# A change to a kernel

A Trainium2 kernel in raw Bass. Each change is traced through the code before it is run; then its result is given, and at the end why.

## The inputs

From the reference program:

~~~python
D_MODEL = 1024
BATCH = 1
SEQ = 1024
DEPTH = 2
N_MIXERS = 4
BLOCK = 128
CONV_K = 4
ROPE_THETA = 10000.0
EPS = 1e-6
LN_EPS = 1e-5
DEEPNORM_ALPHA = (2 * DEPTH) ** 0.25
DEEPNORM_BETA = (8 * DEPTH) ** -0.25
GDN_HEADS = 8
GDN_DK = 128
GDN_DV = 128
GDN_CHUNK = 64
GDN_QK = GDN_HEADS * GDN_DK
GDN_V = GDN_HEADS * GDN_DV
GDN_CONV = 2 * GDN_QK + GDN_V
GDN_IN = GDN_CONV + GDN_V + 2 * GDN_HEADS
SWA_HEADS = 16
SWA_KV_HEADS = 2
SWA_HD = 64
SWA_WINDOW = 128
SWA_Q = SWA_HEADS * SWA_HD
SWA_KV = SWA_KV_HEADS * SWA_HD
SWA_IN = SWA_Q + 2 * SWA_KV + SWA_Q
FOX_HEADS = 16
FOX_HD = 64
FOX_W = FOX_HEADS * FOX_HD
FOX_IN = 4 * FOX_W + FOX_HEADS
MLSTM_HEADS = 8
MLSTM_DQK = 64
MLSTM_DV = 128
MLSTM_CHUNK = 64
MLSTM_QKW = MLSTM_HEADS * MLSTM_DQK
MLSTM_V = MLSTM_HEADS * MLSTM_DV
MLSTM_IN = 2 * MLSTM_QKW + 3 * MLSTM_V + 2 * MLSTM_HEADS
kernel_name = "hybrid_interleaved_gdn_swa_fox_mlstm"
~~~

The reference program's inputs, by name, type and shape:

~~~text
x: float32 [1, 1024, 1024]
a_w_in: float32 [1, 1024, 4112]
a_conv: float32 [1, 4, 3072]
a_a_log: float32 [1, 8]
a_dt_bias: float32 [1, 8]
a_norm_g: float32 [1, 128]
a_w_out: float32 [1, 1024, 1024]
b_w_in: float32 [1, 1024, 2304]
b_sinks: float32 [1, 16]
b_w_out: float32 [1, 1024, 1024]
c_w_in: float32 [0, 1024, 4112]
c_f_bias: float32 [0, 16]
c_q_norm: float32 [0, 64]
c_k_norm: float32 [0, 64]
c_w_out: float32 [0, 1024, 1024]
d_w_in: float32 [0, 1024, 4112]
d_conv: float32 [0, 4, 1024]
d_gate_bias: float32 [0, 16]
d_norm_g: float32 [0, 128]
d_w_out: float32 [0, 1024, 1024]
ln_g: float32 [2, 1024]
ln_b: float32 [2, 1024]
~~~

## The kernel

This version passes the check below. Parts that the changes do not touch are left out, as marked.

~~~python
from contextlib import ExitStack
import numpy as np
import concourse.bass as bass
from concourse import mybir
F32 = mybir.dt.float32
F32R = mybir.dt.float32r
ALU = mybir.AluOpType
ACT = mybir.ActivationFunctionType
P = 128
SEQ = 1024
DM = 1024
NT = SEQ // P
NK = DM // P
HALF = 512
ALPHA = float(4 ** 0.25)
# ... lines 16 to 18 left out
GH = 8
CONV_K = 4
QKV_TILES = 3 * GH
TILES = QKV_TILES + GH
# ... lines 23 to 25 left out
SH = 16
HD = 64
# ... lines 28 to 30 left out
UNITS = SH // 4 * NT
WR = 10
SLICES = 3 * NK
PASSES = 3
GROUP = NK * PASSES
STEP = 3
AT_ROOTS, AT_SCALE, AT_OUT = 0.175, 0.185, 0.2
AT_TOKEN = (0.215, 0.25)
AT_MATRIX, AT_MATRIX_STEP = 0.29, 0.02
# ... lines 40 to 45 stand in the diff
    elif p < GH + 2:
        groups = list(range(QKV_GROUPS + GH * (p - GH), QKV_GROUPS + GH * (p - GH + 1)))
    else:
        groups = []
    last = 2 * TILES - 2
    events = []
    for i, g in enumerate(groups):
        t0 = GROUP * i
        for q in range(0, GROUP, STEP):
            events.append((t0 + q, 0, ("mm", g, q)))
        end = t0 + GROUP - 0.5
        events.append((end, 1, ("end", g, 0)))
        if g % 2 == 0 and g // 2 + 1 < TILES:
            events.append((t0 + 4, 1, ("weights", g // 2 + 1, 0)))
            if g // 2 + 2 < TILES:
                events.append((t0 + 16, 1, ("fetch", g // 2 + 2, 0)))
        if g % 2 == 0 and g // 2 + 1 < TILES:
            events.append((t0 + 9, 1, ("low", g // 2 + 1, 0)))
        for k in range(5 if g < QKV_GROUPS else 2):
            if g < last:
                events.append((end + 0.2 + k * 4.2, 2, ("piece", g, k)))
            elif k == 0:
                events.append((end + 0.2, 2, ("piece", g, k)))
    span = GROUP * max(len(groups), 1)
    slots = []
    if 0 <= p - 3 < GH or 0 <= p - 2 < GH:
# ... lines 72 to 77 stand in the diff
        slots += [(AT_TOKEN[i], ("T", i)) for i in range(2)]
        slots += [(AT_MATRIX + AT_MATRIX_STEP * c, ("M", c)) for c in range(NT + 1)]
    for r in (p - 3, p - 2):
        if 0 <= r < GH:
            blocks, inverse, scan, step = (AT_BLOCKS, AT_INVERSE, AT_SCAN, AT_SCAN_STEP) if r < GH - 1 else \
                                          (LAST_BLOCKS, LAST_INVERSE, LAST_SCAN, LAST_SCAN_STEP)
            items = [(blocks, ("X", 0))] + [(inverse + AT_INVERSE_STEP * i, ("L", i)) for i in range(4)]
            items += [(scan + step * (3 * c + i), ("ABC"[i], c)) for c in range(NT) for i in range(3)]
            shift = p - 2 - r
            slots += [(at - shift, (n, c, r)) for at, (n, c) in items if 0 <= at - shift < 1]
    for at, item in slots:
# ... lines 89 to 103 left out
def hybrid_trunk(nc, x, a_w_in, a_conv, a_a_log, a_dt_bias, a_norm_g, a_w_out, b_w_in, b_sinks, b_w_out,
# ... lines 105 to 107 left out
    w_out = [a_w_out[0], b_w_out[0]]
    blocks_in = nc.dram_tensor("blocks_in", [2, NT * 4, 32, 32], F32).ap()
    blocks_out = nc.dram_tensor("blocks_out", [2, NT * 4, 32, 32], F32).ap()
    ctx = ExitStack()
# ... lines 112 to 143 stand in the diff
        v_new = sbuf(st, "v_new", [P, P])
        decay = [sbuf(st, f"decay{i}", [P, P]) for i in range(2)]
        blocks = sbuf(st, "blocks", [32, 32, 32])
# ... lines 147 to 159 stand in the diff
        st.close()
        st = ExitStack()
        bT = sbuf(st, "bT", [P, NK, SEQ])
        st1 = ExitStack()
        kd = sbuf(st1, "kd", [P, 2, P + SEQ])
# ... lines 165 to 168 left out
        ws_raw = sbuf(stp, "ws_raw", [P, 2, HALF])
        ws_hi = sbuf(stp, "ws_hi", [P, WR, HALF], F32R)
        ws_lo = sbuf(stp, "ws_lo", [P, WR, HALF], F32R)
        cosr = sbuf(stp, "cosr", [P, NT, HD])
        sinr = sbuf(stp, "sinr", [P, NT, HD])
        rot = sbuf(stp, "rot", [P, 2, HALF])
        qr = sbuf(stp, "qr", [P, 2, HALF])
        stp.close()
        stz = ExitStack()
# ... lines 178 to 202 stand in the diff
        s_small = sem("s_small")
        s_xtr = sem("s_xtr")
        s_xhi = sem("s_xhi")
        s_xlo = sem("s_xlo")
# ... lines 207 to 211 left out
        s_group = sem("s_group")
# ... lines 213 to 223 left out
        s_zt = sem("s_zt")
        s_gated = sem("s_gated")
# ... lines 226 to 228 left out
        s_tr = sem("s_tr")
# ... lines 230 to 257 left out
        s_av = sem("s_av")
# ... lines 259 to 267 left out
        L = []
# ... lines 269 to 274 left out
            L[i]["wr"] = [sem(f"l{i}_wr{j}") for j in range(2)]
# ... lines 276 to 288 left out
        z_group = sem("z_group")
# ... lines 290 to 299 left out
        s_pv = sem("s_pv")
        s_ob = sem("s_ob")
        s_bg = sem("s_bg")
# ... lines 303 to 315 left out
        def _(sp):
            for t in range(NT):
                sp.dma_start(tok[:, t, :], x[0, t * P:(t + 1) * P, :]).then_inc(s_x[t], 16)
            sp.dma_start(bias2[:, 0, :], a_dt_bias[0].partition_broadcast(P)).then_inc(s_small, 16)
            sp.dma_start(bias2[:, 1, :], a_a_log[0].partition_broadcast(P)).then_inc(s_small, 16)
            sp.dma_start(norm_g[:, :], a_norm_g[0].rearrange("(p a) -> p a", a=1)).then_inc(s_small, 16)
            for i, buf in enumerate((qT[0], kT[0], qT[1])):
                sp.dma_start(buf[0:CONV_K, :], a_conv[0][:, DM * i:DM * (i + 1)]).then_inc(s_small, 16)
            for h in range(GH):
                sp.wait_ge(s_m, NT * (h + 1))
                for b in range(4):
                    sp.dma_start(blocks_in[h % 2].rearrange("(c b) j i -> b j c i", b=4)[b],
                                 nT[h % 2][32 * b:32 * b + 32, :, 32 * b:32 * b + 32]).then_inc(s_pin, 16)
                sp.wait_ge(s_pin, 64 * (h + 1))
                sp.dma_start(blocks[:, :, :], blocks_in[h % 2]).then_inc(s_pb, 16)
                sp.wait_ge(s_inv, h + 1)
                sp.dma_start(blocks_out[h % 2], blocks[:, :, :]).then_inc(s_pout, 16)
                sp.wait_ge(s_pout, 16 * (h + 1))
                if h:
                    sp.wait_ge(s_y, NT * h)
                else:
                    sp.wait_ge(s_const, 12)
                for b in range(4):
                    sp.dma_start(xT[32 * b:32 * b + 32, :, 32 * b:32 * b + 32],
# ... lines 340 to 350 stand in the diff
                sp.wait_ge(s["olo"], NK)
                sp.dma_start(lng[:, :], ln_g[i].partition_broadcast(P)).then_inc(s["params"], 16)
                sp.dma_start(lnb[:, :], ln_b[i].partition_broadcast(P)).then_inc(s["params"], 16)
                for t in range(NT):
                    if i == 0:
                        if t >= 2:
                            sp.wait_ge(s["yev"], 2 * (t - 1))
                        sp.dma_start(xres[:, t % 2, :], x[0, t * P:(t + 1) * P, :]).then_inc(s["x"][t % 2], 16)
                    else:
                        sp.wait_ge(s["ln"], t + 1)
                        sp.dma_start(out[0, t * P:(t + 1) * P, :], yr[:, t % 2, :]).then_inc(s["o"][t % 2], 16)
            out_stage(0)
            if stop == 0:
                sp.wait_ge(L[0]["ln"], NT)
                sp.dma_start(out[0].rearrange("(t p) n -> p t n", p=P), tok[:, :, :]).then_inc(s_out, 16)
                sp.wait_ge(s_out, 16)
                return
            sp.wait_ge(L[0]["xlo"], 2 * NT)
            sp.dma_start(cosr[:, :, :], rope_cos.rearrange("(t p) d -> p t d", p=P)).then_inc(q_small, 16)
            sp.dma_start(sinr[:, :, :], rope_sin.rearrange("(t p) d -> p t d", p=P)).then_inc(q_small, 16)
            sp.dma_start(sinks[:, :], b_sinks[0].partition_broadcast(P)).then_inc(q_small, 16)
            for n in range(SLICES):
                if n >= 2:
                    sp.wait_ge(q_lo, n - 1)
                bl, k = n // NK, n % NK
                c0, w = ((DM, 256), (0, HALF), (HALF, HALF))[bl]
                sp.dma_start(ws_raw[:, n % 2, 0:w], wb[k * P:(k + 1) * P, c0:c0 + w]).then_inc(q_raw[n % 2], 16)
            sp.wait_ge(q_tev, 3 * NT)
            for j in range(NK):
                if j:
                    sp.wait_ge(z_los, j)
                sp.dma_start(z_raw[:, :, :], wb_tiles[:, :, SWA_Z0 + P * j:SWA_Z0 + P * (j + 1)]).then_inc(z_rawd, 16)
            out_stage(1)
            for j in range(2):
                sp.wait_ge(L[1]["o"][j], 16 * NT // 2)
# ... lines 386 to 431 left out
        def _(pe):
            pe.wait_ge(s_const, 8)
            for t in range(NT):
                pe.wait_ge(s_x[t], 16)
                for b in range(2):
# ... lines 437 to 439 left out
                    for k in range(4):
                        mm = pe.transpose(ps[:, 4 + n % 4, k * P:(k + 1) * P],
# ... lines 442 to 444 left out
            for w in range(QKV_TILES):
                buf = (qT[0], kT[0], qT[1])[w // 8]
                mm = pe.transpose(ps[:, 2, CONV_K * w:CONV_K * (w + 1)], buf[0:CONV_K, (w % 8) * P:(w % 8 + 1) * P],
# ... lines 448 to 450 left out
            def project(g, q):
# ... lines 452 to 457 left out
                for i in range(q, q + STEP):
                    k, j = i // PASSES, i % PASSES
                    lhs = (w_hi, w_hi, w_lo)[j][w % 2]
                    rhs = (act_hi, act_lo, act_hi)[j]
                    mm = pe.matmul(ps[:, g % 2, :], lhs[:, k, :], rhs[:, k, HALF * b:HALF * (b + 1)],
# ... lines 463 to 469 left out
            for c in range(NT):
                mm = pe.transpose(ps[:, 3, 16 * c:16 * (c + 1)], gates[:, c * P:(c + 1) * P], ident[0:16, 0:16])
# ... lines 472 to 477 left out
            def token_major(h, i):
# ... lines 479 to 488 left out
                for bank, src in ((6, qT[h % 3]), (7, kT[h % 3]), (5, vT)):
                    for c in range(4):
                        mm = pe.transpose(ps[:, bank, c * P:(c + 1) * P],
                                          src[:, (4 * i + c) * P:(4 * i + c + 1) * P], ident[:, :])
                mm.then_inc(s_tr, 1)
            def scores(h, c):
# ... lines 495 to 504 left out
                cut = slice(c * P, (c + 1) * P)
# ... lines 506 to 508 left out
            def level(h, i):
# ... lines 510 to 521 left out
                for c in range(NT):
                    if i == 0:
                        for a in (0, 64):
                            b = a + 32
                            mm = pe.matmul(ps[b:b + 32, 6, 32 * c:32 * c + 32], n[a:a + 32, c, b:b + 32],
                                           xr[a:a + 32, c, 0:32], start=True, stop=True)
                    elif i == 1:
                        for a in (0, 64):
                            b = a + 32
                            mm = pe.matmul(ps[a:a + 32, 7, 32 * c:32 * c + 32], uT[b:b + 32, c, 0:32],
                                           xT[b:b + 32, c, b:b + 32], start=True, stop=True)
                        mm = pe.matmul(ps[32:64, 7, 32 * c:32 * c + 32], xT[32:64, c, 32:64], uT[32:64, c, 0:32],
                                       start=True, stop=True)
                    elif i == 2:
                        mm = pe.matmul(ps[64:128, 6, 64 * c:64 * c + 64], n[0:64, c, 64:128], xr[0:64, c, 0:64],
                                       start=True, stop=True)
                    else:
                        mm = pe.matmul(ps[0:64, 7, 64 * c:64 * c + 64], uT[64:128, c, 0:64], xT[64:128, c, 64:128],
                                       start=True, stop=True)
                mm.then_inc(s_lv, 1)
            def with_state(h, c):
                if c == 0:
                    return
                cut = slice(c * P, (c + 1) * P)
# ... lines 546 to 562 left out
            def update(h, c):
# ... lines 564 to 569 left out
                pe.matmul(ps[:, 2, P:2 * P], aT[h % 2][:, c, :], v_new[:, :], start=True, stop=True)\
                  .then_inc(s_av, 1)
            def transpose_out(h):
                pe.wait_ge(s_oscaled, h + 1)
                pe.wait_ge(s_m, NT * min(h + 2, GH))
                for b in range(2):
                    for c in range(4):
                        mm = pe.transpose(ps[:, 5 + b, c * P:(c + 1) * P], o_tok[:, 4 * b + c, :], ident[:, :])
                    mm.then_inc(s_ot, 1)
            for p, events in enumerate(PLANS):
                for kind, a, b in events:
# ... lines 581 to 588 left out
                    elif kind == "L":
                        level(b, a)
                    elif kind == "A":
                        with_state(b, a)
                    elif kind == "B":
                        solve(b, a)
                    elif kind == "C":
                        update(b, a)
            def out_stage(i):
                s = L[i]
                def turn(t):
                    pe.wait_ge(s["ln"], t + 1)
                    for b in range(2):
# ... lines 602 to 629 stand in the diff
            if stop == 0:
                return
            pe.wait_ge(L[0]["xlo"], 2 * NT)
            def project_tokens(n):
                bl, t = n // NT, n % NT
                w = (256, HALF, HALF)[bl]
                if n >= 2:
                    pe.wait_ge(q_rope, n - 1)
                for k in range(NK):
                    sl = bl * NK + k
                    if t == 0:
                        pe.wait_ge(q_lo, sl + 1)
                    for j in range(PASSES):
                        lhs = (act_hi, act_hi, act_lo)[j]
                        rhs = (ws_hi, ws_lo, ws_hi)[j]
                        mm = pe.matmul(ps[:, n % 2, 0:w], lhs[:, k, t * P:(t + 1) * P], rhs[:, sl % WR, 0:w],
                                       start=(k == 0 and j == 0), stop=(k == NK - 1 and j == PASSES - 1))
                mm.then_inc(q_group, 1)
            def turn_tokens(n):
# ... lines 649 to 651 left out
                for c in range(2 if n < NT else 4):
                    mm = pe.transpose(ps[:, 2 + n % 2, c * P:(c + 1) * P], qr[:, n % 2, c * P:(c + 1) * P], ident[:, :])
                mm.then_inc(q_tr, 1)
# ... lines 655 to 661 left out
            def logits(u):
# ... lines 663 to 665 left out
                for i in range(4):
                    r = 64 * (i % 2)
                    mm = pe.matmul(ps[:, 2 + i % 2, 256 * (i // 2):256 * (i // 2 + 1)],
                                   bT[r:r + 64, 2 * jj + i // 2, n * P:(n + 1) * P],
                                   kd[r:r + 64, jj // 2, n * P:(n + 2) * P], start=True, stop=True)
                mm.then_inc(s_s, 1)
            def project_gate(u):
# ... lines 673 to 678 left out
                for i in range(12 * (u % 2), 12 * (u % 2) + 12):
                    k, q = i // PASSES, i % PASSES
                    lhs = (z_hi, z_hi, z_lo)[q][j % 2]
                    rhs = (act_hi, act_lo, act_hi)[q]
                    mm = pe.matmul(ps[:, g % 2, :], lhs[:, k, :], rhs[:, k, HALF * b:HALF * (b + 1)],
# ... lines 684 to 686 left out
            def turn_probs(u):
                pe.wait_ge(s_norm, u + 1)
                for w, done in ((0, s_pe0), (1, s_pe1)):
                    if u >= 1:
                        pe.wait_ge(done, u)
                    for i in range(4):
                        mm = pe.transpose(ps[:, 4 + w, i * P:(i + 1) * P], logit[:, u % 2, i, w * P:(w + 1) * P],
                                          ident[:, :])
                    mm.then_inc(s_pt, 1)
            def values(u):
# ... lines 697 to 702 left out
                for e in range(2):
                    for w in range(2):
                        mm = pe.matmul(ps[64 * e:64 * e + 64, 6 + u % 2, 0:256].rearrange("p (a q) -> p a q", a=2),
# ... lines 706 to 718 left out
        def _(act):
# ... lines 720 to 759 left out
            def evacuate(g):
                b = g % 2
                act.wait_ge(s_group, g + 3)
                if g >= QKV_GROUPS:
# ... lines 764 to 767 left out
                    act.activation(th[:, :], ps[:, b, :], ACT.Tanh, scale=0.5).then_inc(s_zth, 1)
# ... lines 769 to 776 left out
                act.activation(xs[:, b, CONV_K - 1:], ps[:, b, :], ACT.Copy).then_inc(s_evac, 1)
            def gate_tanh(g):
# ... lines 779 to 781 left out
                act.activation(th[:, :], conv[:, :], ACT.Tanh).then_inc(s_th, 1)
            def token_major(h, i):
                act.wait_ge(s_tr, 2 * h + i + 1)
                if h >= 2:
                    act.wait_ge(s_av, NT * (h - 1))
# ... lines 787 to 792 left out
                act.activation(v_tok[h % 2][:, 4 * i:4 * i + 4, :],
                               ps[:, 5, :].rearrange("p (c q) -> p c q", c=4), ACT.Copy).then_inc(s_tev, 1)
                act.wait_ge(s_kd, 2 * h + i + 1)
                for q in range(4):
# ... lines 797 to 799 left out
                    act.activation(sq_junk[:, 1, :], ps[:, 7, q * P:(q + 1) * P], ACT.Square,
                                         accum_out=sc["ssk"][:, h, c:c + 1]).then_inc(s_sk, 1)
            def squares(h, c):
                act.wait_ge(s_o, NT * h + c + 1)
                if NT * h + c >= 2:
# ... lines 805 to 814 stand in the diff
                        gate_tanh(a)
                    elif kind == "weights":
                        high(a)
                    elif kind == "fetch":
                        fetch(a)
                    elif kind == "T":
                        token_major(h, a)
                    elif kind == "OF":
# ... lines 823 to 825 left out
                        if o + 1 < GH:
# ... lines 827 to 837 left out
                    elif kind == "L" and a == 0:
                        act.wait_ge(s_lv, 4 * r + 1)
                        src = ps[:, 6, 0:256].rearrange("p (c j) -> p c j", c=NT)
                        act.activation(uT[32:64, :, 0:32], src[32:64], ACT.Copy)
                        act.activation(uT[96:128, :, 0:32], src[96:128], ACT.Copy).then_inc(s_ut, 1)
                    elif kind == "L" and a == 2:
                        act.wait_ge(s_lv, 4 * r + 3)
                        act.activation(uT[64:128, :, :], ps[64:128, 6, :].rearrange("p (c j) -> p c j", c=NT),
                                       ACT.Copy).then_inc(s_ut, 1)
                    elif kind == "A" and a >= 1:
                        act.wait_ge(s_qs, 7 * r + a)
                        act.activation(q_state[:, :], ps[:, 3, 0:P], ACT.Copy, scale=sc["exp"][:, r, a:a + 1])\
                           .then_inc(s_oq, 1)
                        squares(r, a - 1)
                    elif kind == "B":
                        act.wait_ge(s_y, NT * r + a + 1)
                        act.activation(v_new[:, :], ps[:, 3, P:2 * P], ACT.Copy, scale=sc["cj"][:, r, a:a + 1])\
                           .then_inc(s_vnew, 1)
                    elif kind == "C" and a == NT - 1:
# ... lines 857 to 883 stand in the diff
                    act.activation(mv[:, t % 2, 3:4], mv[:, t % 2, 2:3], ACT.Sqrt).then_inc(s["sqrt"], 1)
                    if i == 0 and t >= 1:
                        high_x(t - 1)
# ... lines 887 to 891 left out
            act.wait_ge(L[0]["xlo"], 2 * NT)
            def high_slice(n):
                w = 256 if n < NK else HALF
                act.wait_ge(q_raw[n % 2], 16 * (n // 2 + 1))
                if n >= WR:
                    act.wait_ge(q_group, NT * ((n - WR) // NK + 1))
                act.activation(ws_hi[:, n % WR, 0:w], ws_raw[:, n % 2, 0:w], ACT.Copy).then_inc(q_hi, 1)
# ... lines 899 to 914 left out
            def high_gate(j):
                act.wait_ge(z_rawd, 16 * (j + 1))
                if j >= 2:
                    act.wait_ge(z_group, 2 * (j - 1))
                act.activation(z_hi[j % 2][:, :, :], z_raw[:, :, :], ACT.Copy).then_inc(z_his, 1)
            high_gate(0)
            for u in range(UNITS + 2):
# ... lines 922 to 927 left out
                if 1 <= u <= UNITS:
                    v = u - 1
                    act.wait_ge(s_pt, 2 * v + 1)
                    if v >= 2:
                        act.wait_ge(s_pv, v - 1)
                    act.activation(prob[:, v % 2, 0], ps[:, 4, :].rearrange("p (i q) -> p i q", i=4), ACT.Copy)\
                       .then_inc(s_pe0, 1)
                if u < UNITS and u % 2:
                    g = u // 2
                    act.wait_ge(z_group, g + 1)
                    if g:
                        act.wait_ge(z_t, g)
# ... lines 940 to 945 stand in the diff
            own = Link(dve, s_dve)
            def low(w):
                dve.wait_ge(s_whi, w + 2)
                dve.tensor_tensor(w_lo[w % 2][:, :, :], w_raw[:, :, :], w_hi[w % 2][:, :, :].bitcast(F32),
                                  ALU.subtract).then_inc(s_wlo, 1)
            low(-1)
            for n in range(2 * NT):
                dve.wait_ge(s_xhi, n + 1)
                t, b = n // 2, n % 2
                cut = (slice(None), slice(4 * b, 4 * b + 4), slice(t * P, (t + 1) * P))
                dve.tensor_tensor(act_lo[cut], ps[:, 4 + n % 4, :].rearrange("p (k q) -> p k q", k=4),
                                  act_hi[cut].bitcast(F32), ALU.subtract).then_inc(s_xlo, 1)
# ... lines 958 to 966 left out
            dve.tensor_scalar(gt[:, 0], lg[:, 0:GH, :], -1.0, 80.0, ALU.mult, ALU.min).then_inc(s_gd, 1)
# ... lines 968 to 985 left out
            dve.tensor_tensor(gt[:, 1], gt[:, 0], sc["gc"][:, :, :], ALU.subtract).then_inc(s_gd, 1)
# ... lines 987 to 989 left out
            def piece(g, k):
# ... lines 991 to 1024 left out
                else:
                    dve.wait_ge(s_th, g + 1)
                    kind = w % 3
                    if kind == 2:
                        if h >= 1:
                            dve.wait_ge(s_tr, 2 * h)
# ... lines 1031 to 1049 left out
            def exponents(h, c):
# ... lines 1051 to 1053 left out
                dve.scalar_tensor_tensor(decay[c % 2][:, :], ps[:, 7, 0:P], sc["gc"][:, h, c:c + 1], causal[:, :],
                                         ALU.subtract, ALU.min).then_inc(s_dp, 1)
            def matrices(h, c):
                dve.wait_ge(s_dt, NT * h + c + 1)
                dve.wait_ge(s_kk, NT * h + c + 1)
                bank = 5 + c % 2
                if c == 0:
                    own.wait()
                own.next(dve.scalar_tensor_tensor(nT[h % 2][:, c, :], ps[:, bank, 0:P], sc["ncj"][:, h, c:c + 1],
# ... lines 1063 to 1072 stand in the diff
                        low(a)
                    elif kind == "OF":
                        if o >= 0:
                            dve.wait_ge(s_sso, NT * (o + 1))
                            dve.scalar_tensor_tensor(sc["sso"][:, o, :], sc["sso"][:, o, :], 1.0 / P,
                                                     sc["aq"][:, o, :], ALU.mult, ALU.add).then_inc(s_of, 1)
                    elif kind == "T":
                        dve.wait_ge(s_tr, 2 * h + a + 1)
                        if h >= 2:
                            dve.wait_ge(s_av, NT * (h - 1))
                        dve.tensor_tensor(k_dec[h % 2][:, 4 * a:4 * a + 4, :],
# ... lines 1084 to 1114 left out
                    elif kind == "L" and a == 1:
                        dve.wait_ge(s_lv, 4 * r + 2)
                        src = ps[:, 7, 0:256].rearrange("p (c j) -> p c j", c=NT)
                        dve.tensor_copy(xT[0:32, :, 32:64], src[0:32])
                        dve.tensor_copy(xT[64:96, :, 96:128], src[64:96])
                        dve.tensor_copy(xr[32:64, :, 0:32], src[32:64]).then_inc(s_xl, 1)
# ... lines 1121 to 1124 left out
                    elif kind == "A" and a >= 1:
# ... lines 1126 to 1128 left out
                        dve.scalar_tensor_tensor(resid[:, :], ps[:, 2, 0:P], sc["nexp"][:, r, a:a + 1],
                                                 v_tok[r % 2][:, a, :], ALU.mult, ALU.add).then_inc(s_resid, 1)
                    elif kind == "C":
# ... lines 1132 to 1139 left out
                        dve.wait_ge(s_av, NT * r + a + 1)
                        if a == 0:
                            dve.tensor_copy(o_tok[:, 0, :], ps[:, 2, P:2 * P]).then_inc(s_o, 1)
                        else:
                            dve.wait_ge(s_oq, 7 * r + a)
                            dve.tensor_tensor(o_tok[:, a, :], ps[:, 2, P:2 * P], q_state[:, :], ALU.add)\
# ... lines 1146 to 1166 stand in the diff
                    q = t % 2
                    dve.wait_ge(s["y"], t + 1)
                    if i == 0:
                        dve.wait_ge(s["x"][q], 16 * (t // 2 + 1))
                    elif t >= 2:
                        dve.wait_ge(s["o"][q], 16 * (t // 2))
                    if t:
                        dve.wait_ge(s["ln"], t)
                    x_old = xres[:, q, :] if i == 0 else tok[:, t, :]
                    for half in range(2):
                        cut = slice(HALF * half, HALF * (half + 1))
                        dve.scalar_tensor_tensor(yr[:, q, cut], x_old[:, cut], ALPHA, ps[:, 2 * q + half, :],
                                                 ALU.mult, ALU.add).then_inc(s["yev"], 1)
                    for half in range(2):
                        dve.wait_ge(s["yev"], 2 * t + half + 1)
                        own.next(dve.bn_stats(stats[:, q, half, :], yr[:, q, HALF * half:HALF * (half + 1)]))
                    own.wait()
                    own.next(dve.bn_aggr(mv[:, q, 0:2], stats[:, q, :, :].rearrange("p a b -> p (a b)")))
                    own.wait()
                    dve.tensor_scalar(mv[:, q, 2:3], mv[:, q, 1:2], LN_EPS, None, ALU.add).then_inc(s["st"], 1)
# ... lines 1187 to 1189 left out
                    own.next(dve.tensor_scalar(yr[:, q, :], yr[:, q, :], mv[:, q, 0:1], mv[:, q, 3:4],
                                               ALU.subtract, ALU.mult))
                    own.wait()
                    own.next(dve.tensor_tensor(yr[:, q, :], yr[:, q, :], lng[:, :], ALU.mult))
                    own.wait()
                    dst = tok[:, t, :] if i == 0 else yr[:, q, :]
                    dve.tensor_tensor(dst, yr[:, q, :], lnb[:, :], ALU.add).then_inc(s["ln"], 1)
# ... lines 1197 to 1204 left out
            def low_slice(n):
                w = 256 if n < NK else HALF
                dve.wait_ge(q_hi, n + 1)
                dve.tensor_tensor(ws_lo[:, n % WR, 0:w], ws_raw[:, n % 2, 0:w], ws_hi[:, n % WR, 0:w].bitcast(F32),
                                  ALU.subtract).then_inc(q_lo, 1)
# ... lines 1210 to 1212 left out
            for n in range(3 * NT):
# ... lines 1214 to 1222 left out
                src = ps[:, n % 2, 0:w].rearrange("p (h d) -> p h d", h=heads)
# ... lines 1224 to 1249 left out
            for u in range(UNITS + 2):
                if u < UNITS:
# ... lines 1252 to 1269 left out
                    dve.tensor_tensor(sm["off"][:, q, :], sinks[:, 4 * jj:4 * jj + 4], sm["max"][:, q, :],
                                      ALU.subtract).then_inc(s_neg, 1)
                if 1 <= u <= UNITS:
# ... lines 1273 to 1275 left out
                    if v >= 2:
                        dve.wait_ge(s_pv, v - 1)
# ... lines 1278 to 1294 left out
                if u >= 2:
                    v = u - 2
                    jj, n = v // NT, v % NT
                    dve.wait_ge(s_pv, v + 1)
                    dve.tensor_copy(bT[:, 2 * jj:2 * jj + 2, n * P:(n + 1) * P],
                                    ps[:, 6 + v % 2, 0:256].rearrange("p (a q) -> p a q", a=2)).then_inc(s_ob, 1)
                    if n == NT - 1:
                        dve.wait_ge(s_ob, v + 1)
                        dve.wait_ge(z_t, 4 * (jj + 1))
                        for i in range(2):
                            dve.scalar_tensor_tensor(bT[:, 2 * jj + i, :], zg[:, i, :], 0.5, bT[:, 2 * jj + i, :],
                                                     ALU.mult, ALU.mult).then_inc(s_bg, 1)
                if u < UNITS and u % 2:
                    g = u // 2
                    j, b = g // 2, g % 2
                    dve.wait_ge(z_th, g + 1)
                    if j >= 2:
                        dve.wait_ge(s_bg, 2 * (j // 2))
                    dve.scalar_tensor_tensor(zg[:, j % 2, HALF * b:HALF * (b + 1)], zt[:, :], 1.0, ps[:, g % 2, :],
# ... lines 1314 to 1319 stand in the diff
def rope_tables():
    half = HD // 2
    inv = np.float32(10000.0) ** (-np.arange(half, dtype=np.float32) / np.float32(half))
    ang = np.arange(SEQ, dtype=np.float32)[:, None] * inv[None, :]
    cos, sin = np.cos(ang), np.sin(ang)
    return (np.concatenate([cos, cos], axis=1).astype(np.float32),
            np.concatenate([-sin, sin], axis=1).astype(np.float32))
def kernel(**inputs):
# ... lines 1328 to 1331 left out
    named = [(n, np.ascontiguousarray(inputs[n])) for n in _INS] + [("rope_cos", cos), ("rope_sin", sin)]
# ... lines 1333 to 1340 left out
~~~

## The check

Each version is built for the chip and then run in the instruction-level simulator with its race detector on. The run must end, and the outputs must be finite and agree with the reference within bounds. A version can fail by a data race, a semaphore race, a deadlock, NaN or inf, wrong values, a read of memory that it has not written, or a refusal by the build. The simulator fills memory that was never written with NaN and refuses most reads of bytes that still belong to an earlier tile.

## Change 1, to the kernel above

~~~diff
--- before.py
+++ after.py
@@ -40,6 +40,7 @@
 AT_BLOCKS, AT_INVERSE, AT_INVERSE_STEP = 0.4, 0.465, 0.02
 AT_SCAN, AT_SCAN_STEP = 0.54, 0.026
 LAST_BLOCKS, LAST_INVERSE, LAST_SCAN, LAST_SCAN_STEP = 0.21, 0.23, 0.32, 0.028
+EARLY = (3, 6)
 def plan(p):
     if p < GH:
         groups = list(range(6 * p, 6 * p + 6))
@@ -72,6 +73,8 @@
         slots += [(AT_ROOTS, ("OF", 0))]
     if 0 <= p - 3 < GH:
         slots += [(AT_SCALE, ("OS", 0)), (AT_OUT, ("OT", 0))]
+    if p == GH + 2:
+        slots += [(0.1 + 0.2 * k, ("W", k)) for k in range(EARLY[0])]
     if 0 <= p - 2 < GH:
         slots += [(AT_SCALE, ("VS", 0))]
     if 0 <= p - 1 < GH:
@@ -112,32 +115,40 @@
     with ctx:
         def sem(name):
             return ctx.enter_context(nc.semaphore(name))
+        taken = [0]
         def sbuf(stack, name, shape, dt=F32):
+            taken[0] += 4 * int(np.prod(shape[1:]))
             return stack.enter_context(nc.sbuf_tensor(name, shape, dt))
         ps = ctx.enter_context(nc.psum_tensor("ps", [P, 8, HALF], F32))
         act_hi = sbuf(ctx, "act_hi", [P, NK, SEQ], F32R)
         act_lo = sbuf(ctx, "act_lo", [P, NK, SEQ], F32R)
         tok = sbuf(ctx, "tok", [P, NT, SEQ])
         ident = sbuf(ctx, "ident", [P, P])
+        taken[0] = 0
         st = ExitStack()
-        qT = [sbuf(st, f"qT{i}", [P, SEQ]) for i in range(3)]
-        kT = [sbuf(st, f"kT{i}", [P, SEQ]) for i in range(3)]
-        vT = sbuf(st, "vT", [P, SEQ])
-        k_dec = [sbuf(st, f"k_dec{i}", [P, NT, P]) for i in range(2)]
-        v_tok = [sbuf(st, f"v_tok{i}", [P, NT, P]) for i in range(2)]
-        aT = [sbuf(st, f"aT{i}", [P, NT, P]) for i in range(2)]
-        nT = [sbuf(st, f"nT{i}", [P, NT, P]) for i in range(2)]
+        qT, kT, k_dec, v_tok, aT, nT = [None] * 3, [None] * 3, [None] * 2, [None] * 2, [None] * 2, [None] * 2
+        def head_buffers(odd, spare):
+            for i in (1,) if odd else (0, 2):
+                qT[i] = sbuf(st, f"qT{i}", [P, SEQ])
+                kT[i] = sbuf(st, f"kT{i}", [P, SEQ])
+            nT[odd] = sbuf(st, f"nT{odd}", [P, NT, P])
+            if not spare:
+                late_buffers(odd)
+        def late_buffers(odd):
+            k_dec[odd] = sbuf(st, f"k_dec{odd}", [P, NT, P])
+            v_tok[odd] = sbuf(st, f"v_tok{odd}", [P, NT, P])
+            aT[odd] = sbuf(st, f"aT{odd}", [P, NT, P])
+        head_buffers(1, False)
         xT = sbuf(st, "xT", [P, NT, P])
         o_tok = sbuf(st, "o_tok", [P, NT, P])
         o_flat = o_tok[:, :, :].rearrange("p a b -> p (a b)")
         xr = o_flat[:, 0:NT * 64].rearrange("p (c j) -> p c j", c=NT)
         uT = o_flat[:, NT * 64:NT * 128].rearrange("p (c j) -> p c j", c=NT)
+        head_buffers(0, True)
         w_raw = sbuf(st, "w_raw", [P, NK, P])
         w_hi = [sbuf(st, f"w_hi{i}", [P, NK, P], F32R) for i in range(2)]
         w_lo = [sbuf(st, f"w_lo{i}", [P, NK, P], F32R) for i in range(2)]
-        xs = sbuf(st, "xs", [P, 2, HALF + CONV_K - 1])
         conv = sbuf(st, "conv", [P, HALF])
-        th = sbuf(st, "th", [P, HALF])
         state = sbuf(st, "state", [P, P])
         resid = sbuf(st, "resid", [P, P])
         q_state = sbuf(st, "q_state", [P, P])
@@ -147,13 +158,18 @@
         rank1 = sbuf(st, "rank1", [32, 256])
         tri = sbuf(st, "tri", [P, P])
         causal = sbuf(st, "causal", [P, P])
+        bias2 = sbuf(st, "bias2", [P, 2, GH])
+        convw = sbuf(st, "convw", [P, CONV_K, QKV_TILES])
+        sq_junk = sbuf(st, "sq_junk", [P, 2, P])
+        sso_junk = sbuf(st, "sso_junk", [P, 2, P])
         sc = {n: sbuf(st, "sc_" + n, [P, GH, NT]) for n in
               ("beta", "g", "gc", "exp", "nexp", "kdec", "elast", "ssk", "ssq", "cj", "ncj", "rk", "aq", "sso")}
-        bias2 = sbuf(st, "bias2", [P, 2, GH])
-        convw = sbuf(st, "convw", [P, CONV_K, QKV_TILES])
         norm_g = sbuf(st, "norm_g", [P, 1])
-        sq_junk = sbuf(st, "sq_junk", [P, 2, P])
-        sso_junk = sbuf(st, "sso_junk", [P, 2, P])
+        xs = sbuf(st, "xs", [P, 2, HALF + CONV_K - 1])
+        th = sbuf(st, "th", [P, HALF])
+        spare_at = taken[0]
+        vT = sbuf(st, "vT", [P, SEQ])
+        late_buffers(0)
         gates = vT[0:16, :]
         conv_rows = qT[0][0:CONV_K, :]
         gt = conv[:, :].rearrange("p (a h c) -> p a h c", a=8, h=GH)
@@ -178,25 +194,32 @@
         z_raw = sbuf(stz, "z_raw", [P, NK, P])
         z_hi = [sbuf(stz, f"z_hi{i}", [P, NK, P], F32R) for i in range(2)]
         z_lo = [sbuf(stz, f"z_lo{i}", [P, NK, P], F32R) for i in range(2)]
-        zg = sbuf(stz, "zg", [P, 2, SEQ])
         zt = sbuf(stz, "zt", [P, HALF])
         logit = sbuf(stz, "logit", [P, 2, 4, 2 * P])
         prob = sbuf(stz, "prob", [P, 2, 2, 4, P])
         sm = {n: sbuf(stz, "sm_" + n, [P, 2, 4]) for n in ("max", "neg", "sum", "off", "sink", "den", "rden")}
+        zg = sbuf(stz, "zg", [P, 2, SEQ])
         stz.close()
         st1.close()
         st.close()
+        taken[0] = 0
         st = ExitStack()
         lng = sbuf(st, "lng", [P, DM])
         lnb = sbuf(st, "lnb", [P, DM])
         xres = sbuf(st, "xres", [P, 2, DM])
         yr = sbuf(st, "yr", [P, 2, DM])
-        fill = sbuf(st, "fill", [P, 2 * DM])
         stats = sbuf(st, "stats", [P, 2, 2, 6])
         mv = sbuf(st, "mv", [P, 2, 4])
+        fill = sbuf(st, "fill", [P, (4 * NK * DM - taken[0]) // 4])
+        wo_hi, wo_lo = [None] * NK, [None] * NK
+        for k in range(1, NK):
+            wo_hi[k] = sbuf(st, f"wo_hi{k}", [P, DM], F32R)
+        for k in range(1, NK):
+            wo_lo[k] = sbuf(st, f"wo_lo{k}", [P, DM], F32R)
+        gap = sbuf(st, "gap", [P, (spare_at - taken[0]) // 4])
         wo_raw = sbuf(st, "wo_raw", [P, 2, DM])
-        wo_hi = sbuf(st, "wo_hi", [P, NK, DM], F32R)
-        wo_lo = sbuf(st, "wo_lo", [P, NK, DM], F32R)
+        wo_hi[0] = sbuf(st, "wo_hi0", [P, DM], F32R)
+        wo_lo[0] = sbuf(st, "wo_lo0", [P, DM], F32R)
         st.close()
         s_const = sem("s_const")
         s_x = [sem(f"s_x{t}") for t in range(NT)]
@@ -340,11 +363,10 @@
                                  blocks_out[h % 2].rearrange("(c b) j i -> b j c i", b=4)[b]).then_inc(s_xt, 16)
             def out_stage(i):
                 s = L[i]
-                if i == 0:
-                    sp.wait_ge(s_gated, 2 * GH)
-                else:
-                    sp.wait_ge(s_bg, NK)
                 for k in range(NK):
+                    if i == 0 and k < 2:
+                        sp.wait_ge(s_tr, 2 * GH)
+                        sp.wait_ge(s_av, NT * (GH - 1))
                     if k >= 2:
                         sp.wait_ge(s["wolo"], k - 1)
                     sp.dma_start(wo_raw[:, k % 2, :], w_out[i][k * P:(k + 1) * P, :]).then_inc(s["wr"][k % 2], 16)
@@ -602,28 +624,37 @@
                         n = 2 * t + b
                         if n >= 4:
                             pe.wait_ge(s["xlo"], n - 3)
+                        elif n >= 2:
+                            pe.wait_ge(s["yev"], 6)
                         for k in range(4):
-                            mm = pe.transpose(ps[:, 4 + n % 4, k * P:(k + 1) * P],
+                            mm = pe.transpose(ps[:, 4 + (n + 2) % 4, k * P:(k + 1) * P],
                                               tok[:, t, (4 * b + k) * P:(4 * b + k + 1) * P], ident[:, :])
                         mm.then_inc(s["xtr"], 1)
-                for t in range(NT):
-                    if t >= 2:
-                        pe.wait_ge(s["yev"], 2 * (t - 1))
-                    cut = slice(t * P, (t + 1) * P)
+                banks = (0, 2, 4, 0, 2, 0, 2, 0)
+                before = (None, None, None, 0, 1, 3, 4, 5)
+                def step(t, k):
+                    for half in range(2):
+                        for j in range(PASSES):
+                            lhs = (act_hi, act_hi, act_lo)[j]
+                            rhs = (wo_hi, wo_lo, wo_hi)[j][k]
+                            mm = pe.matmul(ps[:, banks[t] + half, :], lhs[:, k, t * P:(t + 1) * P],
+                                           rhs[:, HALF * half:HALF * (half + 1)],
+                                           start=(k == 0 and j == 0), stop=(k == NK - 1 and j == PASSES - 1))
+                    if k == NK - 1:
+                        mm.then_inc(s["y"], 1)
+                for k in range(NK):
+                    pe.wait_ge(s["olo"], k + 1)
+                    pe.wait_ge(s["wolo"], k + 1)
+                    step(0, k)
+                    step(1, k)
+                for t in range(2, NT):
+                    if before[t] is not None:
+                        pe.wait_ge(s["yev"], 2 * (before[t] + 1))
                     for k in range(NK):
-                        if t == 0:
-                            pe.wait_ge(s["olo"], k + 1)
-                            pe.wait_ge(s["wolo"], k + 1)
-                        for half in range(2):
-                            for j in range(PASSES):
-                                lhs = (act_hi, act_hi, act_lo)[j]
-                                rhs = (wo_hi, wo_lo, wo_hi)[j]
-                                mm = pe.matmul(ps[:, 2 * (t % 2) + half, :], lhs[:, k, cut],
-                                               rhs[:, k, HALF * half:HALF * (half + 1)],
-                                               start=(k == 0 and j == 0), stop=(k == NK - 1 and j == PASSES - 1))
-                    mm.then_inc(s["y"], 1)
-                    if i == 0 and t >= 1:
-                        turn(t - 1)
+                        step(t, k)
+                    if i == 0:
+                        for u in ((0,), (1,), (2, 3), (4,), (5,), (6,))[t - 2]:
+                            turn(u)
                 if i == 0:
                     turn(NT - 1)
             out_stage(0)
@@ -805,10 +836,28 @@
                     act.wait_ge(s_sso, NT * h + c - 1)
                 act.activation(sso_junk[:, c % 2, :], o_tok[:, c, :], ACT.Square, accum_out=sc["sso"][:, h, c:c + 1])\
                    .then_inc(s_sso, 1)
+            def high_out(i, k):
+                if i == 0:
+                    act.wait_ge(s_group, 2 * TILES + 2)
+                    act.wait_ge(s_gated, 2 * (k + 1))
+                else:
+                    act.wait_ge(z_group, 2 * NK)
+                    act.wait_ge(s_bg, k + 1)
+                act.activation(act_hi[:, k, :], (tok, bT)[i][:, k, :], ACT.Copy).then_inc(L[i]["ohi"], 1)
+            def high_wo(i, k):
+                act.wait_ge(L[i]["wr"][k % 2], 16 * (k // 2 + 1))
+                if k == 1 and i == 0:
+                    act.wait_ge(s_av, NT * GH)
+                elif k == 1:
+                    act.wait_ge(s_pv, UNITS)
+                act.activation(wo_hi[k][:, :], wo_raw[:, k % 2, :], ACT.Copy).then_inc(L[i]["wohi"], 1)
             for p, events in enumerate(PLANS):
                 h, o = p - 1, p - 3
                 for kind, a, b in events:
                     r = b
+                    if kind == "W":
+                        high_out(0, a)
+                        high_wo(0, a)
                     if kind == "end":
                         evacuate(a)
                     elif kind == "piece" and a < QKV_GROUPS and b == 3:
@@ -857,27 +906,17 @@
                         squares(r, a)
             def out_stage(i):
                 s = L[i]
-                src = (tok, bT)[i]
-                if i == 0:
-                    act.wait_ge(s_group, 2 * TILES + 2)
-                else:
-                    act.wait_ge(z_group, 2 * NK)
                 for k in range(NK):
-                    if i == 0:
-                        act.wait_ge(s_gated, 2 * (k + 1))
-                    else:
-                        act.wait_ge(s_bg, k + 1)
-                    act.activation(act_hi[:, k, :], src[:, k, :], ACT.Copy).then_inc(s["ohi"], 1)
-                    if k == 0:
-                        act.wait_ge((s_gated, s_bg)[i], (2 * GH, NK)[i])
-                    act.wait_ge(s["wr"][k % 2], 16 * (k // 2 + 1))
-                    act.activation(wo_hi[:, k, :], wo_raw[:, k % 2, :], ACT.Copy).then_inc(s["wohi"], 1)
+                    if k >= EARLY[i]:
+                        high_out(i, k)
+                    if k >= (EARLY[0], 1)[i]:
+                        high_wo(i, k)
                 def high_x(t):
                     for b in range(2):
                         n = 2 * t + b
                         act.wait_ge(s["xtr"], n + 1)
                         act.activation(act_hi[:, 4 * b:4 * b + 4, t * P:(t + 1) * P],
-                                       ps[:, 4 + n % 4, :].rearrange("p (k q) -> p k q", k=4), ACT.Copy)\
+                                       ps[:, 4 + (n + 2) % 4, :].rearrange("p (k q) -> p k q", k=4), ACT.Copy)\
                            .then_inc(s["xhi"], 1)
                 for t in range(NT):
                     act.wait_ge(s["st"], t + 1)
@@ -940,6 +979,11 @@
                     act.activation(zt[:, :], ps[:, g % 2, :], ACT.Tanh, scale=0.5).then_inc(z_th, 1)
                 if u % 4 == 1 and u // 4 + 1 < NK:
                     high_gate(u // 4 + 1)
+                if u == UNITS - 1:
+                    high_wo(1, 0)
+                elif u >= UNITS:
+                    for k in range(3 * (u - UNITS), 3 * (u - UNITS) + 3):
+                        high_out(1, k)
             out_stage(1)
         @block.vector
         def _(dve):
@@ -1063,10 +1107,23 @@
                                                   decay[c % 2][:, :], ALU.mult, ALU.mult))
                 dve.tensor_tensor(aT[h % 2][:, c, :], ps[:, bank, P:2 * P], decay[c % 2][:, :], ALU.mult)\
                    .then_inc(s_m, 1)
+            def low_out(i, k):
+                dve.wait_ge(L[i]["ohi"], k + 1)
+                dve.tensor_tensor(act_lo[:, k, :], (tok, bT)[i][:, k, :], act_hi[:, k, :].bitcast(F32), ALU.subtract)\
+                   .then_inc(L[i]["olo"], 1)
+            def low_wo(i, k):
+                dve.wait_ge(L[i]["wohi"], k + 1)
+                if k == NK - 1:
+                    dve.wait_ge((s_gated, s_bg)[i], (2 * GH, NK)[i])
+                dve.tensor_tensor(wo_lo[k][:, :], wo_raw[:, k % 2, :], wo_hi[k][:, :].bitcast(F32), ALU.subtract)\
+                   .then_inc(L[i]["wolo"], 1)
             for p, events in enumerate(PLANS):
                 h, o = p - 1, p - 3
                 for kind, a, b in events:
                     r = b
+                    if kind == "W":
+                        low_out(0, a)
+                        low_wo(0, a)
                     if kind == "piece":
                         piece(a, b)
                     elif kind == "low":
@@ -1146,21 +1203,18 @@
                                .then_inc(s_o, 1)
             def out_stage(i):
                 s = L[i]
-                src = (tok, bT)[i]
                 own = Link(dve, s["dve"])
                 for k in range(NK):
-                    dve.wait_ge(s["ohi"], k + 1)
-                    dve.tensor_tensor(act_lo[:, k, :], src[:, k, :], act_hi[:, k, :].bitcast(F32), ALU.subtract)\
-                       .then_inc(s["olo"], 1)
-                    dve.wait_ge(s["wohi"], k + 1)
-                    dve.tensor_tensor(wo_lo[:, k, :], wo_raw[:, k % 2, :], wo_hi[:, k, :].bitcast(F32),
-                                      ALU.subtract).then_inc(s["wolo"], 1)
+                    if k >= EARLY[i]:
+                        low_out(i, k)
+                    if k >= (EARLY[0], 1)[i]:
+                        low_wo(i, k)
                 def low_x(t):
                     for b in range(2):
                         n = 2 * t + b
                         dve.wait_ge(s["xhi"], n + 1)
                         cut = (slice(None), slice(4 * b, 4 * b + 4), slice(t * P, (t + 1) * P))
-                        dve.tensor_tensor(act_lo[cut], ps[:, 4 + n % 4, :].rearrange("p (k q) -> p k q", k=4),
+                        dve.tensor_tensor(act_lo[cut], ps[:, 4 + (n + 2) % 4, :].rearrange("p (k q) -> p k q", k=4),
                                           act_hi[cut].bitcast(F32), ALU.subtract).then_inc(s["xlo"], 1)
                 dve.wait_ge(s["params"], 32)
                 for t in range(NT):
@@ -1314,6 +1368,11 @@
                                              ALU.add, ALU.mult).then_inc(z_t, 1)
                 if u % 4 == 1 and u // 4 + 1 < NK:
                     low_gate(u // 4 + 1)
+                if u == UNITS - 1:
+                    low_wo(1, 0)
+                elif u >= UNITS:
+                    for k in range(3 * (u - UNITS), 3 * (u - UNITS) + 3):
+                        low_out(1, k)
             out_stage(1)
 _INS = ["x", "a_w_in", "a_conv", "a_a_log", "a_dt_bias", "a_norm_g", "a_w_out", "b_w_in", "b_sinks", "b_w_out",
         "ln_g", "ln_b"]
~~~

### Trace

1. The diff in order.
- Constants: `EARLY = (3, 6)`. `plan` gains ("W", k), k=0..2, for p == 10.
- Allocation: `taken` counts bytes. The head buffers are reordered, with vT, k_dec0, v_tok0 and aT0 last. zg moves last. wo_hi and wo_lo become lists, with `fill` before them and `gap` before wo_raw, wo_hi[0] and wo_lo[0].
- SP `out_stage`: the s_gated and s_bg waits go. For i=0, k<2 it waits s_tr 16 and s_av 56.
- PE `out_stage`: turn banks become `4 + (n + 2) % 4`; output banks become `banks = (0, 2, 4, 0, 2, 0, 2, 0)` with yev waits from `before`.
- ACT: `high_out` and `high_wo`, early calls, new turn bank.
- DVE: `low_out` and `low_wo`, early calls, new turn bank.

2. SBUF bytes, counted from the end of ident.
- The first group is 6·4096, then xT and o_tok reach 32768. Five head buffers reach 53248. w_raw, w_hi and w_lo reach 73728. conv reaches 75776.
- state, resid, q_state and v_new reach 77824. decay and blocks reach 82944. rank1, tri and causal reach 84992. bias2, convw and the two junks reach 87488.
- sc reaches 91072, norm_g 91076, xs 95196 and th 97244, so spare_at = 97244. vT and three late buffers reach 113628.
- The persistent part is 3·32768 + 512 = 98816. The total is 212444 against about 208 KiB usable. The same buffers existed before, so the sum is unchanged and fits.

3. Output-stage layout.
- lng, lnb, xres and yr take 24576, stats and mv reach 24704, and fill reaches 32768. wo_hi[1..7] reach 61440 and wo_lo[1..7] reach 90112. The gap reaches 97244.
- wo_raw is at 97244..105436, over vT and k_dec0. wo_hi[0] lies over v_tok0 and wo_lo[0] over aT0. This matches the intent in raw bytes.

4. Can the early wo_raw load hit live data? vT is last read by the transposes that end in s_tr; 2 per head gives 16. k_dec0, v_tok0 and aT0 belong to even heads, the last being head 6, and s_av 56 covers its eight updates. SP waits for both before the DMA. ACT and DVE follow through wr and wohi. Closed.

5. Early W items in p=10.
- `high_out(0, k)` waits s_group 66, all projection reads of act_hi, and s_gated 2, 4, 6.
- Head 7's last scan slot is 0.32 + 0.028·23 = 0.964, so it ends in p=9. `high_wo(0, 1)` waits s_av 64 before it overwrites qT0.
- wo_lo[1] and wo_lo[2] cover w_hi[1] and w_lo[0], finished by s_group 66. The lines that increment s_gated are left out; the plan puts the z groups of heads 0 to 2 in p=8, so no cycle appears.

6. Stage 1 early items. `high_wo(1, 0)` at u=31 needs wr 16. SP sends that after z_los 7, which DVE reaches at u=21. `high_out(1, k)` needs s_bg up to 3 at u=32 and up to 6 at u=33. The increments come at v=7, 15 and 23, so 6 is reached by u=25. wo_hi[1] waits s_pv 32, and wo_lo[7] waits s_bg 8 because of zg. The exact sizes in lines 165 to 167 are left out; nothing printed contradicts the layout.

7. Turn banks. n=0 gives bank 6, n=1 gives 7, n=2 gives 4 and n=3 gives 5. ACT `high_x` and DVE `low_x` use the same `(n + 2) % 4`. For n=2 and 3, PE waits yev 6, meant to free banks 4 and 5 after t=2. Writers and readers of the turned data agree.

8. Output banks, PE side. t=0 writes banks 0,1; t=1 writes 2,3; t=2 writes 4,5; t=3 writes 0,1; t=4 writes 2,3; t=5 writes 0,1; t=6 writes 2,3; t=7 writes 0,1. The waits: t=2 none, t=3 yev 2, t=4 yev 4, t=5 yev 8, t=6 yev 10, t=7 yev 12.

9. Does the DVE evacuation follow this table? Its line is printed outside the hunks: `ps[:, 2 * q + half, :]` with `q = t % 2`. The hunk at old 1146 ends with `for t in range(NT):`, and the next starts at old 1314, so the line is unchanged. It reads:
- t=0: 0,1, right. t=1: 2,3, right.
- t=2: 0,1, while PE wrote 4,5.
- t=3: 2,3, while PE wrote 0,1.
- t=4: 0,1, while PE wrote 2,3.
- t=5: 2,3 against 0,1. t=6: 0,1 against 2,3. t=7: 2,3 against 0,1.
From t=2 on every token tile takes another tile's sum.

10. Is the misdirected read at least ordered?
- Stage 0, t=2: DVE waits y 3, the x slot and ln 2, then reads banks 0,1 and brings yev to 5 and 6.
- PE after y 3 runs `turn(0)`, which waits ln 1. Then t=3 waits `2 * (before[3] + 1)` = 2, met since DVE's t=0, and issues its first matmul with start=True into bank 0.
- PE has no wait on yev 5 or 6 before that write, and DVE has no wait on t=3's matmuls before that read. Neither ln 1 nor ln 2 orders them: both precede the DVE read.
- So a TensorE write and a VectorE read of bank 0, all partitions, are unordered. The Trainium skill's PSUM page says a TensorE write with a VectorE read on one bank and quadrant at the same time raises `PSUM_COLLISION`, and asks for guarding by bank.

11. Does the old protocol give a hidden order? The removed wait `2 * (t - 1)` gave t=3 yev 4 and matched the two-pair rotation. The new waits protect only the three-pair table, which DVE does not use. For t=4, PE waits yev 4 and writes banks 2,3; DVE's t=3 read of banks 2,3 raises yev to 7 and 8, again unguarded. The fault repeats.

12. Weighing. The SBUF overlays and early copies close by the waits in steps 4 to 6. The DVE bank index certainly gives wrong numbers, but those appear only when outputs are compared. The unordered PE write against the DVE read of bank 0, at t=3 and t=2 of stage 0, exists on every schedule and is met while the run is in progress. The forecast is a data race first, with wrong values behind it.

Verdict before the run: it fails with a data race (chance of passing: 3 in 100).

### Result

The version failed with a data race.

~~~text
RaceCondition: Single-core race (core 0)
WRITE(wo_raw) without proper synchronization with prior op READ(th) which is DVE instruction #808, but this WRITE is only synchronized with DVE instructions through #807. The current op is SDMA packets on HWDGE queue of SP (qSPDynamicHW) engines 0,1,2,3,4,5,6,7,8,9,10,11,12,13,14,15 (#94 on engine 0).
Prior Instruction I-11944 : DVE TensorScalarPtr wait:S[s_gated]>=7 out=[dt.float32@xs_set+3:[[1030, 128], [1, 512]]] in=[dt.float32@th_set:[[512, 128], [1, 512]], 1, dt.float32@ps_set:[[4096, 128], [1, 512]]] op0=AluOpType.add reverse0=False op1=AluOpType.mult reverse1=False apply_transpose=False is_tensor_scalar_addr=False is_scalar_tensor_tensor=True is_tensor_tensor_scan=False negate_second_output=False  update:S[s_zt]++1
Current Instruction I-188 :  SP DMACopy wait:S[s_av]>=56 out=[dt.float32@wo_raw_set:[[2048, 128], [1, 1024]]] in=[dt.float32@in_a_w_out_set:[[1024, 128], [1, 1024]]] queue=qSPDynamicHW mode=Copy oob_is_err=True cce_op=AluOpType.bypass single_packet=False ant_dge_precooked=True  update:S[l0_wr0]+=16
~~~

## Trying a fix

The SP load of `wo_raw`, which waited `s_av` 56, races with DVE instruction #808, a gate operation with `wait:S[s_gated]>=7` that reads `th`. The two should only touch. `taken[0] += 4 * int(np.prod(shape[1:]))` counts bare bytes, whereas tensors likely occupy multiples of 32. `norm_g` (4) then takes 32 and `xs` (4120) takes 4128, so `th` ends at 97280, not 97244. `gap` of 7132 bytes takes 7136 and puts `wo_raw` at 97248: 32 bytes of `th` are shared. A repair can count padded sizes; a wait for the gates' reads of `th` would delay the early load. Separately, step 9's slip stands: DVE reads `2 * q + half` where PE writes `banks[t] + half`, so the reader needs the same table.

~~~diff
--- before.py
+++ after.py
@@ -118,5 +118,5 @@
         taken = [0]
         def sbuf(stack, name, shape, dt=F32):
-            taken[0] += 4 * int(np.prod(shape[1:]))
+            taken[0] += (4 * int(np.prod(shape[1:])) + 31) // 32 * 32
             return stack.enter_context(nc.sbuf_tensor(name, shape, dt))
         ps = ctx.enter_context(nc.psum_tensor("ps", [P, 8, HALF], F32))
@@ -1230,5 +1230,6 @@
                     for half in range(2):
                         cut = slice(HALF * half, HALF * (half + 1))
-                        dve.scalar_tensor_tensor(yr[:, q, cut], x_old[:, cut], ALPHA, ps[:, 2 * q + half, :],
+                        dve.scalar_tensor_tensor(yr[:, q, cut], x_old[:, cut], ALPHA,
+                                                 ps[:, (0, 2, 4, 0, 2, 0, 2, 0)[t] + half, :],
                                                  ALU.mult, ALU.add).then_inc(s["yev"], 1)
                     for half in range(2):
~~~

With 32-byte rounding `spare_at` is 97280 and `gap` is 7168 bytes, so `wo_raw` starts where `vT` does. The group ends at 113664, and 212480 bytes in all fit the usable space of about 208 KiB. DVE now reads the banks PE wrote, and yev 2, 4, 8, 10, 12 free each pair before reuse, while yev 6 guards `turn(1)`. The risks are a different padding unit and an overlay hazard in the left-out lines, such as those of the second stage. Chance of passing: 84 in 100.

The patched version passed the check.

The pass bears out that counting in steps of 32 bytes frees `wo_raw` from `th`. It does not settle the allocator's unit by itself, because a unit of 16 bytes would give the same two results; the addresses below take 32. It cures the fault without added order and gives up nothing of the change: the early load, overlays and bank table stay. The DVE bank line was mended too, but no run tested either hunk alone, so the pass does not prove that one was needed. The patched version was not run on a chip. No other printed line places a buffer by a byte total that leaves out the padding.

## Why change 1 failed

A buffer placed by a byte total lands where intended only if the total counts what the allocator takes, padding included; that follows from the code's `gap` arithmetic. Before the change, `sp.wait_ge(s_gated, 2 * GH)` ordered the load behind every gate operation, so an overlap of these buffers was harmless.

The second rule, from the Trainium skill's PSUM page, is to guard PSUM by bank. PE's waits on `yev` do so only if DVE evacuates the banks PE filled.

A chip could be harmed: the load may replace the last 8 floats per partition of `th` before their read, and a later tanh may overwrite loaded weights.

The trace in hindsight. The outcome, a data race, was forecast from another cause: steps 9 to 12 rest it on PSUM banks, while the message names `wo_raw` against `th`.

Step 2's "spare_at = 97244" is the code's number, but its "th 97244" is false as an address: `th` ends at 97280. Its 91076 after `norm_g`, 95196 after `xs` and 113628 at the end are likewise 91104, 95232 and 113664, and "The total is 212444" is 212480.

Step 3's "wo_raw at 97244..105436, over vT and k_dec0" is 97248..105440, over the tail of `th` too. Its "The gap reaches 97244" is 97248, and `wo_hi[0]` and `wo_lo[0]` each start 32 bytes before the buffer the step names, in the tails of `k_dec0` and `v_tok0`. Step 4's "Closed" therefore left out the z gate's reads of `th`, and step 12's "The SBUF overlays and early copies close" fails likewise.

The bank mismatch of step 9 holds by the code, though no message named it; in the patched version DVE follows PE's table. Steps 5 and 6 partly leaned on left-out lines.

To carry over. When a change places a buffer by a hand-kept byte total and drops the wait that freed the old region, recount the total at the allocator's padding for every shape that is not a multiple of 32 bytes, then check the neighbour just before the boundary.
